# A change to a kernel

A Trainium2 kernel in raw Bass. Each change is traced through the code before it is run; then its result is given, and at the end why.

## The inputs

From the reference program:

~~~python
D_MODEL = 1024
BATCH = 1
SEQ = 1024
DEPTH = 2
EPS = 1e-6
PLE_DIM = 256
D_FF = 4 * D_MODEL
N_EVEN = (DEPTH + 1) // 2
N_ODD = DEPTH // 2
S5_WIDTH = D_MODEL // 2
S5_GROUP = 16
S5_GROUPS = S5_WIDTH // S5_GROUP
S5_STATE = 64
HG_WIDTH = D_MODEL // 2
HG_HEADS = 4
HG_DK = HG_WIDTH // HG_HEADS
HG_DV = HG_WIDTH // HG_HEADS
HG_CHUNK = 64
EVEN_IN = S5_WIDTH + 4 * HG_WIDTH
N_Q_HEADS = 16
N_KV_HEADS = 4
HEAD_DIM = D_MODEL // N_Q_HEADS
Q_PER_KV = N_Q_HEADS // N_KV_HEADS
WINDOW = 128
ATT_BLOCK = WINDOW
ODD_IN = (N_Q_HEADS + 2 * N_KV_HEADS) * HEAD_DIM
kernel_name = "hybrid_s5_hgrn2_swa_sink_trunk"
~~~

The reference program's inputs, by name, type and shape:

~~~text
x: float32 [1, 1024, 1024]
p: float32 [2, 1, 1024, 256]
mix_norm: float32 [2, 1024]
mlp_norm: float32 [2, 1024]
ple_norm: float32 [2, 1024]
final_norm: float32 [1024]
w_in_even: float32 [1, 1024, 2560]
w_out_even: float32 [1, 1024, 1024]
s5_lam_re: float32 [1, 32, 64]
s5_lam_im: float32 [1, 32, 64]
s5_log_dt: float32 [1, 32]
s5_b_re: float32 [1, 32, 64, 16]
s5_b_im: float32 [1, 32, 64, 16]
s5_c_re: float32 [1, 32, 16, 64]
s5_c_im: float32 [1, 32, 16, 64]
s5_d: float32 [1, 32, 16]
s5_w_glu: float32 [1, 512, 512]
s5_b_glu: float32 [1, 512]
hgrn_lb_logits: float32 [1, 512]
hgrn_norm: float32 [1, 4, 128]
w_qkv_odd: float32 [1, 1024, 1536]
w_o_odd: float32 [1, 1024, 1024]
attn_sinks: float32 [1, 16]
w_mlp_in: float32 [2, 1024, 4096]
w_mlp_out: float32 [2, 4096, 1024]
w_ple_up: float32 [2, 256, 1024]
w_ple_gate: float32 [2, 1024, 1024]
~~~

## The kernel

This version passes the check below. Parts that the changes do not touch are left out, as marked.

~~~python
from contextlib import ExitStack, contextmanager
import numpy as np
import concourse.bass as bass
from concourse import mybir
F32, F32R = mybir.dt.float32, mybir.dt.float32r
ALU, ACT = mybir.AluOpType, mybir.ActivationFunctionType
X = mybir.AxisListType.X
P = 128
D, T, FF, PLE = 1024, 1024, 4096, 256
KT = D // P
NB = T // P
HALF = 512
EPS = 1e-6
S5W, GRP, STATES = 512, 16, 64
GROUPS, PAIRS = 32, 16
L = 8
CH = T // L
HEADS = 4
LEVELS = [64, 32, 16, 8, 4, 2, 1]
HG_STEPS, AT_STEPS = 22, 36
QH, KVH, HD = 16, 4, 64
FAR = 1.0e32
CREDIT = 1
TWO_PI = 6.283185307179586
MAGIC = 12582912.0
SLAB = dict(u=0, heads=4, glu=20, out=22, mlp0=30, gate0=94, up0=102, qkv=104, wo=116, mlp1=124, gate1=188, up1=196)
UNIT = dict(u=0, heads=4, glu=20, out=24, mlp0=32, gate0=96, up0=104, qkv=112, wo=124, mlp1=132, gate1=196, up1=204)
ROW = dict(mix=0, mlp=16, ple=32, final=48, head_norm=56, b_glu=60, lb=64, d=68, lam_re=72, lam_im=88)
N_ROWS = 104
class Own:
    def __init__(self, eng, sem):
        self.eng, self.sem, self.n, self.taken = eng, sem, 0, 0
    def __call__(self, ins):
        ins.then_inc(self.sem, 1)
        self.n = self.n + 1
        self.taken += 1
        self.eng.wait_ge(self.sem, self.n)
    @contextmanager
    def loop(self, count, steps):
        base, outer = self.n, self.taken
        with self.eng.Fori(0, count) as i:
            self.n, self.taken = i * steps + base, 0
            yield i
        assert self.taken == steps, (self.taken, steps)
        self.n, self.taken = base + count * steps, outer + count * steps
def build(nc, a, out):
    ctx = ExitStack()
    base = 16512
    def at(name, shape, dt, offset):
        return nc.alloc_sbuf_tensor_at(name, shape, dt, offset=offset)
    K = 1024
    H_AT, XAH_AT, XAL_AT, XBH_AT, XBL_AT = (base + i * 32 * K for i in range(5))
    RAW_AT = base + 160 * K
    W_AT = RAW_AT + 8 * K
    MISC_AT = W_AT + 16 * K
    H = at("residual", [P, KT, T], F32, H_AT)
    XAh, XAl = at("x_hi", [P, KT, T], F32R, XAH_AT), at("x_lo", [P, KT, T], F32R, XAL_AT)
    XBh, XBl = at("mid_hi", [P, KT, T], F32R, XBH_AT), at("mid_lo", [P, KT, T], F32R, XBL_AT)
    RAW = at("w_raw", [P, 2, KT * P], F32, RAW_AT)
    WH, WL = at("w_hi", [P, 2, KT * P], F32R, W_AT), at("w_lo", [P, 2, KT * P], F32R, W_AT + 8 * K)
    RSTD = at("rstd", [P, T], F32, MISC_AT)
    ST = [at(f"stage{i}", [P, T], F32, MISC_AT + (1 + i) * 4 * K) for i in range(4)]
    SUMSQ, SQ = ST[3], ST[2]
    small_at = [MISC_AT + 20 * K]
    def small(name, shape):
        n = -(-int(np.prod(shape[1:])) * 4 // 32) * 32
        o = small_at[0]
        small_at[0] += n
        assert small_at[0] <= 229368, small_at[0]
        return at(name, shape, F32, o)
    ident, ones = small("identity", [P, P]), small("ones", [P, P])
    COLS = small("vectors", [P, N_ROWS])
    dist = small("distance", [P, 2 * P])
    sink, slope = small("sinks", [P, QH]), small("neg_slopes", [P, QH])
    log_dt = small("s5_log_dt", [P, GROUPS])
    keep, floor_ = small("one_minus_lb", [P, HEADS]), small("lb_floor", [P, HEADS])
    sm = small("softmax_stats", [P, 8, 4])
    phase = small("s5_phase", [P, 6, PAIRS])
    def col(name, i):
        return COLS[:, ROW[name] + i:ROW[name] + i + 1]
    U = at("s5_u", [P, GROUPS, CH], F32, H_AT)
    TOEP = at("s5_toeplitz", [P, GROUPS, P], F32, H_AT + 16 * K)
    EW = at("s5_end_weights", [P, PAIRS, 2, P], F32, XBH_AT)
    YS = at("s5_y_chunks", [P, GROUPS, CH], F32, XBH_AT)
    BA = at("s5_ba", [P, 2, PAIRS, L, GRP], F32, XBH_AT + 16 * K)
    GK = at("s5_kernel", [GRP, GROUPS, P], F32, XBH_AT + 16 * K)
    CR = at("s5_state", [P, 2, PAIRS, CH], F32, XBH_AT + 16 * K)
    ROT = at("s5_rotation", [P, 2, PAIRS, CH], F32, XBL_AT)
    CA = at("s5_ca", [P, 2, PAIRS, L, GRP], F32, XBL_AT + 16 * K)
    CROW = at("s5_c_rows", [P, 2, 2, P], F32, XBL_AT)
    BRAW = at("s5_b", [P, 2, PAIRS, GRP], F32, XBL_AT + 2 * K)
    BB = at("s5_bbar", [P, 2, PAIRS, GRP], F32, XBL_AT + 4 * K)
    C0 = at("s5_c", [P, 2, PAIRS, GRP], F32, XBL_AT + 6 * K)
    PW = at("s5_powers", [P, 2, PAIRS, L + 1], F32, XBL_AT + 8 * K)
    PR = at("s5_params", [P, 28, PAIRS], F32, XBL_AT + 10 * K)
    PT1 = at("s5_tmp", [P, 1024], F32, XBL_AT + 12 * K)
    YT = at("s5_y", [P, 4, T], F32, H_AT)
    UT = at("s5_ut", [P, 4, T], F32, H_AT + 16 * K)
    XS = at("x_tokens", [P, NB, D], F32, XBH_AT)
    ROWS = at("vector_rows", [N_ROWS, P], F32, MISC_AT + 4 * K)
    hg = XAH_AT
    FQIG = at("hg_fqig", [P, 4, T], F32, hg)
    LVL = at("hg_levels", [P, 7, T], F32, hg + 16 * K)
    BC = at("hg_cumulative", [P, T], F32, hg + 44 * K)
    KK = at("hg_k", [P, T], F32, hg + 48 * K)
    QB = at("hg_q_decayed", [P, T], F32, hg + 52 * K)
    KD = at("hg_k_decayed", [P, T], F32, hg + 56 * K)
    OUTH = at("hg_out", [P, T], F32, hg + 60 * K)
    MASK = at("hg_masks", [P, 8, P], F32, H_AT + 16 * K)
    MP = at("hg_masked", [P, 2, 8, P], F32, H_AT + 20 * K)
    VT = at("hg_v_tokens", [P, 2, P], F32, H_AT + 28 * K)
    KDT = at("hg_kd_tokens", [P, 2, P], F32, H_AT + 29 * K)
    AT = at("hg_att", [P, 2, P], F32, H_AT + 30 * K)
    SS = at("hg_state", [P, P], F32, H_AT + 31 * K)
    TA = at("hg_tmp_a", [P, T], F32, H_AT + 0)
    TB = at("hg_tmp_b", [P, T], F32, H_AT + 4 * K)
    TC = at("hg_tmp_c", [P, T], F32, H_AT + 8 * K)
    TD = at("hg_tmp_d", [P, T], F32, H_AT + 12 * K)
    AQ = at("at_q", [P, 2, T], F32, XAH_AT)
    AK = at("at_k", [P, T], F32, XAH_AT + 8 * K)
    AV = at("at_v", [HD, T], F32, XAH_AT + 12 * K)
    AVT = at("at_v_tokens", [P, NB, HD], F32, XAH_AT + 16 * K)
    BIAS = at("at_bias", [P, 4, 2 * P], F32, XAH_AT + 18 * K)
    SC = at("at_scores", [P, 2, 4, 2 * P], F32, XAH_AT + 22 * K)
    PT = at("at_probs_t", [P, 2, 2, 4, P], F32, XAL_AT)
    PTh, PTl = at("p_hi", [P, 2, T], F32R, XBH_AT), at("p_lo", [P, 2, T], F32R, XBH_AT + 8 * K)
    PIN = at("p_tokens", [P, NB, PLE], F32, XBH_AT + 16 * K)
    GATE = at("gate", [P, KT, T], F32, XBL_AT)
    OT = at("out_tokens", [P, 2, D], F32, XBL_AT)
    def dram(name, shape):
        return nc.dram_tensor(name, shape, F32, kind="Internal").ap()
# ... lines 132 to 135 left out
    qkv_dram = dram("qkv_dram", [12 * P, T])
    with ctx:
        PS = ctx.enter_context(nc.psum_tensor("ps", [P, 8, HALF], F32))
        ACC = [PS[:, 0:2, :], PS[:, 2:4, :]]
        def flat(ap):
            return ap.rearrange("p a b -> p (a b)")
        def sem(name):
            return ctx.enter_context(nc.semaphore(name))
# ... lines 144 to 150 left out
        hg_loaded hg_dve hg_act hg_pool hg_tr hg_tr_copied hg_lvl_done hg_lvl_read hg_att hg_o_done hg_o_copied
        hg_ds_done hg_state hg_y_ready
        hg_ss hg_ss_read hg_head_done dist_ready slopes_ready
        at_q_loaded at_vt_done at_vt_copied at_qk_done at_scored at_max at_exp at_den at_norm at_pt_done at_pt_copied at_o_done at_o_hi at_o_done_lo
        p_loaded p_tr p_hi p_ready gate_done fin_ready fin_tr fin_copied""".split()
        S = {n: sem(n) for n in names}
        w_loaded = [sem(f"w_loaded{i}") for i in range(2)]
        spilled = [sem(f"spilled{i}") for i in range(2)]
        x_loaded = [sem(f"x_loaded{i}") for i in range(NB)]
        out_stored = [sem(f"out_stored{i}") for i in range(2)]
        def free_of(u):
            if 4 <= u < 20:
                return S["acc_free_act"], u - 3
            return S["acc_free"], (u + 1 if u < 4 else u - 15)
        block = ctx.enter_context(nc.Block())
        @block.sync
        def _(sp):
            def load(b, need, src):
                if need is not None:
                    sp.wait_ge(S["w_ready"], need)
                dst = RAW[:, b, :].rearrange("p (k n) -> p k n", n=src.shape[-1])
                sp.dma_start(dst, src).then_inc(w_loaded[b], 16)
            def cols(w, c):
                return w[:, c].rearrange("(k p) n -> p k n", p=P)
# ... lines 175 to 178 left out
            def mlp(s0, i):
                w_in, w_out = a["w_mlp_in"][i], a["w_mlp_out"][i]
                with sp.Fori(0, 4) as c:
                    with sp.Fori(0, 4) as m:
                        for b in range(2):
                            load(b, c * 16 + m * 2 + (s0 + b - 1), cols(w_in, bass.ds(c * 1024 + m * 256 + b * P, P)))
                    with sp.Fori(0, 4) as m:
                        for b in range(2):
                            src = w_out[bass.ds(c * 1024, 1024), bass.ds(m * 256 + b * P, P)]
                            load(b, c * 16 + m * 2 + (s0 + 8 + b - 1), src.rearrange("(k p) n -> p k n", p=P))
# ... lines 189 to 193 left out
            for t in range(NB):
                sp.dma_start(XS[:, t, :], a["x"][0, t * P:(t + 1) * P, :]).then_inc(x_loaded[t], 16)
                if t in (1, 3):
                    b = (t - 1) // 2
# ... lines 198 to 209 left out
            for b in range(2):
                sp.wait_ge(spilled[b], 16 * 10)
            sp.wait_ge(S["acc_done"], 20)
            sp.dma_start(FQIG[:, :, :], fqig_dram[0:4 * P, :].rearrange("(j p) t -> p j t", p=P)).then_inc(S["hg_loaded"], 16)
            with sp.Fori(1, HEADS) as hd:
                sp.wait_ge(S["hg_head_done"], hd)
                src = fqig_dram[bass.ds(hd * 4 * P, 4 * P), :].rearrange("(j p) t -> p j t", p=P)
                sp.dma_start(FQIG[:, :, :], src).then_inc(S["hg_loaded"], 16)
            sp.wait_ge(S["hg_head_done"], HEADS)
            sp.wait_ge(S["h_spilled"], 16)
            sp.dma_start(H[:, :, :], h_dram.rearrange("(k p) t -> p k t", p=P)).then_inc(S["h_restored"], 16)
            with sp.Fori(1, 4) as i:
                for b in range(2):
# ... lines 223 to 227 left out
            w = a["w_o_odd"][0]
            for b in range(2):
                load(b, SLAB["wo"] + b - 1, cols(w, slice(b * P, (b + 1) * P)))
            with sp.Fori(0, KVH) as g:
                for b in range(2):
                    sp.wait_ge(spilled[b], 16 * 16)
                sp.wait_ge(S["at_vt_done"], g + CREDIT)
                sp.wait_ge(S["at_qk_done"], g * NB + CREDIT)
                sp.dma_start(AQ[:, :, :], qkv_dram[bass.ds(g * 256, 256), :].rearrange("(j p) t -> p j t", p=P)).then_inc(S["at_q_loaded"], 16)
                for r in range(2):
                    sp.dma_start(AK[r * HD:(r + 1) * HD, :], qkv_dram[bass.ds(g * HD + 1024, HD), :]).then_inc(S["at_q_loaded"], 16)
                sp.dma_start(AV[:, :], qkv_dram[bass.ds(g * HD + 1280, HD), :]).then_inc(S["at_q_loaded"], 16)
            with sp.Fori(1, 4) as i:
                for b in range(2):
                    load(b, i * 2 + (SLAB["wo"] + b - 1), cols(w, bass.ds(i * 256 + b * P, P)))
# ... lines 243 to 245 left out
            for n in range(NB):
                sp.wait_ge(S["fin_copied"], n + 1)
                sp.dma_start(out[0, n * P:(n + 1) * P, :], OT[:, n % 2, :]).then_inc(out_stored[n % 2], 16)
            for b in range(2):
                sp.wait_ge(out_stored[b], 16 * NB // 2)
        @block.gpsimd
        def _(pool):
# ... lines 253 to 265 left out
            def split(b, s, visit, used):
                pool.wait_ge(w_loaded[b], visit)
                if used is not None:
                    pool.wait_ge(S["acc_done"], used)
                pool.nop().then_inc(S["pool_passed"], 1)
                pool.tensor_copy(WH[:, b, :], RAW[:, b, :]).then_inc(S["w_hi_done"], 1)
                pool.wait_ge(S["w_hi_done"], s)
                pool.tensor_tensor(WL[:, b, :], RAW[:, b, :], WH[:, b, :].bitcast(F32), ALU.subtract).then_inc(S["w_ready"], 1)
            def one(s, used):
                split(s % 2, s + 1, 16 * (s // 2 + 1), used)
# ... lines 276 to 325 left out
            ups("up0", "qkv", 12)
            for s in range(SLAB["wo"], SLAB["wo"] + 2):
                one(s, s - SLAB["wo"] + UNIT["wo"] - 1)
            with pool.Fori(0, KVH) as g:
                for n in range(NB):
                    lo = P if n == 0 else 0
                    pr = SC[:, n % 2, :, lo:]
                    den = sm[:, 4 + n % 2, :].unsqueeze(2).to_broadcast([P, 4, 2 * P - lo])
                    pool.wait_ge(S["at_den"], g * NB + (n + 1))
                    pool.tensor_tensor(pr, pr, den, ALU.mult).then_inc(S["at_norm"], 1)
            with pool.Fori(1, 4) as i:
                for b in range(2):
# ... lines 338 to 342 left out
        def _(pe):
            for name in "hg_o_done at_vt_done at_qk_done at_pt_done".split():
                pe.nop().then_inc(S[name], CREDIT)
            def unit(acc, wh, wl, xh, xl, kts=KT, k0=0, ready=None):
                for k in range(kts):
                    if ready is not None:
# ... lines 349 to 356 left out
            def one(s, u, x, **kw):
                pe.wait_ge(S["w_ready"], s + 1)
                if u >= 2:
                    pe.wait_ge(*free_of(u - 2))
                unit(ACC[u % 2], whs[s % 2], wls[s % 2], *x, **kw)
# ... lines 362 to 367 left out
            XA, XB = (XAh, XAl), (XBh, XBl)
# ... lines 369 to 525 left out
            def mlp(name, norm, mid0):
                s, u = SLAB[name], UNIT[name]
                first_two(s, u, norm)
                run(s + 2, u + 2, 6, XA)
                def down_two(c):
                    for b in range(2):
                        pe.wait_ge(S["w_ready"], c * 16 + (s + 8 + b + 1))
                        pe.wait_ge(S["acc_free"], c * 16 + (free_of(u + 8)[1] + b - 2))
                        ready = (lambda k: (S["mid_ready"], c * 8 + (mid0 + k + 1))) if b == 0 else None
                        unit(ACC[b], whs[b], wls[b], *XB, ready=ready)
                def two(off, x):
                    for b in range(2):
                        pe.wait_ge(S["w_ready"], off + (s + b + 1))
                        pe.wait_ge(S["acc_free"], off + (free_of(u)[1] + b - 2))
                        unit(ACC[b], whs[b], wls[b], *x)
                with pe.Fori(0, 3) as c:
                    down_two(c)
                    with pe.Fori(0, 3) as m:
                        two(c * 16 + m * 2 + 10, XB)
                    with pe.Fori(0, 4) as m:
                        two(c * 16 + m * 2 + 16, XA)
                for b in range(2):
                    ready = (lambda k: (S["mid_ready"], mid0 + 24 + k + 1)) if b == 0 else None
                    one(s + 56 + b, u + 56 + b, XB, ready=ready)
                run(s + 58, u + 58, 6, XB)
            def embed(i, norm):
                s, u = SLAB[f"gate{i}"], UNIT[f"gate{i}"]
                first_two(s, u, norm)
                pe.wait_ge(S["p_loaded"], 16 * (i + 1))
                pe.wait_ge(S["ss_read"], norm + 1)
                for k in range(2):
                    for t in range(NB):
                        ins = pe.transpose(PS[:, 4 + 2 * k + t // 4, (t % 4) * P:(t % 4 + 1) * P],
                                           PIN[:, t, k * P:(k + 1) * P], ident[:, :])
                    ins.then_inc(S["p_tr"], 1)
                run(s + 2, u + 2, 6, XA)
                s, u = SLAB[f"up{i}"], UNIT[f"up{i}"]
                for n in range(2):
                    pe.wait_ge(S["w_ready"], s + n + 1)
                    wh = WH[:, n, :].rearrange("p (k n) -> p k n", n=HALF)
                    wl = WL[:, n, :].rearrange("p (k n) -> p k n", n=HALF)
                    if n == 0:
                        pe.wait_ge(S["p_ready"], 2 * (i + 1))
                    for j in range(4):
                        v = u + 4 * n + j
                        pe.wait_ge(*free_of(v - 2))
                        unit(ACC[v % 2], wh[:, :, j * P:(j + 1) * P], wl[:, :, j * P:(j + 1) * P], PTh, PTl, kts=2)
# ... lines 573 to 576 left out
            for u in (122, 123):
                pe.wait_ge(*free_of(u))
            pe.wait_ge(S["ss_read"], 4)
            with pe.Fori(0, KVH) as g:
                pe.wait_ge(S["at_q_loaded"], g * 64 + 64)
                pe.wait_ge(S["at_o_done_lo"], g * NB + CREDIT)
                pe.nop().then_inc(S["pe_passed"], 1)
                for n in range(NB):
                    ins = pe.transpose(PS[:, 3, n * HD:(n + 1) * HD], AV[:, n * P:(n + 1) * P], ident[0:HD, 0:HD])
                ins.then_inc(S["at_vt_done"], 1)
                pe.wait_ge(S["at_vt_copied"], g + 1)
                def scores(n):
                    lo = P if n == 0 else 0
                    b = n % 2
                    e = g * NB + n
                    pe.wait_ge(S["at_scored"], e + (CREDIT - 1)) if n >= 1 else pe.wait_ge(S["at_scored"], e + CREDIT)
                    for j in range(4):
                        rows = slice(HD * (j % 2), HD * (j % 2 + 1))
                        o = PS[:, 4 + 2 * b + j % 2, (j // 2) * 256 + lo:(j // 2 + 1) * 256]
                        ins = pe.matmul(o, AQ[rows, j // 2, n * P:(n + 1) * P],
                                        AK[rows, (n - 1) * P + lo:(n + 1) * P], start=True, stop=True)
                    ins.then_inc(S["at_qk_done"], 1)
                def outputs(n):
                    b = n % 2
                    e = g * NB + n
                    halves = (1,) if n == 0 else (0, 1)
                    pe.wait_ge(S["at_norm"], e + 1)
                    pe.wait_ge(S["at_pt_copied"], e + CREDIT)
                    for h in halves:
                        for j in range(4):
                            ins = pe.transpose(PS[:, h, j * P:(j + 1) * P], SC[:, b, j, h * P:(h + 1) * P], ident[:, :])
                    ins.then_inc(S["at_pt_done"], 1)
                    pe.wait_ge(S["at_pt_copied"], e + (1 + CREDIT))
                    pe.wait_ge(S["at_o_done_lo"], e + (CREDIT - 1)) if n >= 1 else pe.wait_ge(S["at_o_done_lo"], e + CREDIT)
                    for r in range(2):
                        for h in halves:
                            ins = pe.matmul(PS[HD * r:HD * (r + 1), 2 + b, 0:256], AVT[:, n - 1 + h, :],
                                            PT[:, b, h, 2 * r:2 * r + 2, :], start=(h == halves[0]), stop=(h == 1))
                    ins.then_inc(S["at_o_done"], 1)
                scores(0)
                for n in range(1, NB):
                    scores(n)
                    outputs(n - 1)
                outputs(NB - 1)
            pe.wait_ge(S["at_o_done_lo"], KVH * NB + CREDIT)
            one(SLAB["wo"], UNIT["wo"], XB)
            one(SLAB["wo"] + 1, UNIT["wo"] + 1, XB)
# ... lines 624 to 640 left out
        def _(act):
            for name in "hg_tr_copied hg_o_copied at_pt_copied".split():
                act.nop().then_inc(S[name], CREDIT)
            own = Own(act, S["act_step"])
            def fn(o, i, f, **kw):
                return act.activation(o, i, f, **kw)
# ... lines 647 to 649 left out
            def settle():
                act.nop().then_inc(S["act_passed"], 1)
            def rows(name, n, src):
                act.dma_start(ROWS[ROW[name]:ROW[name] + n, :], src).then_inc(S["rows_loaded"], 16)
            rows("mix", 16, a["mix_norm"].rearrange("i (k p) -> (i k) p", p=P))
# ... lines 655 to 662 left out
            rows("lam_im", 16, a["s5_lam_im"][0].rearrange("(q two) p -> q (two p)", two=2))
            act.dma_start(sink[:, :], a["attn_sinks"][0].unsqueeze(0).to_broadcast([P, QH])).then_inc(S["sinks_loaded"], 16)
            act.dma_start(log_dt[:, :], a["s5_log_dt"][0].unsqueeze(0).to_broadcast([P, GROUPS])).then_inc(S["s5_raw_loaded"], 16)
            for r, (b, c) in enumerate((("s5_b_re", "s5_c_re"), ("s5_b_im", "s5_c_im"))):
# ... lines 667 to 774 left out
            with own.loop(HEADS, 5) as hd:
# ... lines 776 to 812 left out
                settle()
                fn(XBh[:, bass.ds(hd + 4, 1), :].rearrange("p a t -> p (a t)"), TD[:, :], ACT.Copy).then_inc(S["mid_hi_done"], 1)
            finish(1, "mlp", 0)
            def hidden(u, m):
                act.wait_ge(S["acc_free"], u)
                own(fn(ST[1][:, :], ST[0][:, :], ACT.Square))
                settle()
                fn(XBh[:, bass.ds(m, 1), :].rearrange("p a t -> p (a t)"), ST[1][:, :], ACT.Copy).then_inc(S["mid_hi_done"], 1)
            def mlp(name, norm_after, gain, g0):
                f0 = free_of(UNIT[name])[1]
                start = own.n
                with act.Fori(0, 4) as c:
                    with act.Fori(0, 8) as m:
                        own.n = c * 8 + m + start
                        hidden(c * 16 + m + f0, m)
                own.n = start + 32
                finish(norm_after, gain, g0)
            def embed(i, norm, nroot, after):
                u0 = UNIT[f"gate{i}"]
                act.wait_ge(S["acc_done"], u0)
                act.dma_start(PIN[:, :, :], a["p"][i, 0].rearrange("(t p) e -> p t e", p=P)).then_inc(S["p_loaded"], 16)
                root(nroot)
                for m in range(KT):
                    act.wait_ge(S["acc_free"], free_of(u0)[1] + m)
                    fn(GATE[:, m, :], ST[m % 2][:, :], ACT.Sigmoid).then_inc(S["gate_done"], 1)
                    if m in (2, 3):
                        k = m - 2
                        act.wait_ge(S["p_tr"], 2 * i + k + 1)
                        fn(PTh[:, k, :], flat(PS[:, 4 + 2 * k:6 + 2 * k, :]), ACT.Copy).then_inc(S["p_hi"], 1)
                finish(*after)
            mlp("mlp0", 2, "ple", 0)
            embed(0, 2, 1, (3, "mix", 8))
            root(2)
            for u in range(12):
                act.wait_ge(S["acc_free"], free_of(UNIT["qkv"])[1] + u)
                act.dma_start(qkv_dram[u * P:(u + 1) * P, :], ST[u % 2][:, :]).then_inc(spilled[u % 2], 16)
            with act.Fori(0, KVH) as g:
                act.wait_ge(S["at_vt_done"], g + (1 + CREDIT))
                fn(AVT[:, :, :].rearrange("p n d -> p (n d)"), PS[:, 3, :], ACT.Copy).then_inc(S["at_vt_copied"], 1)
                def exps(n):
                    b, lo, e = n % 2, (P if n == 0 else 0), g * NB + n
                    act.wait_ge(S["at_max"], e + 1)
                    for j in range(4):
                        fn(SC[:, b, j, lo:], SC[:, b, j, lo:], ACT.Exp, bias=sm[:, b, j:j + 1], accum_out=sm[:, 2 + b, j:j + 1])
                    fn(sm[:, 6 + b, :], sm[:, 6 + b, :], ACT.Exp).then_inc(S["at_exp"], 1)
                def outs(n):
                    b, e = n % 2, g * NB + n
                    halves = slice(1, 2) if n == 0 else slice(0, 2)
                    act.wait_ge(S["at_pt_done"], e + (1 + CREDIT))
                    fn(PT[:, b, halves, :, :].rearrange("p h j t -> p (h j t)"),
                       PS[:, halves, :].rearrange("p h t -> p (h t)"), ACT.Copy).then_inc(S["at_pt_copied"], 1)
                    act.wait_ge(S["at_o_done"], e + 1)
                    settle()
                    fn(XBh[:, bass.ds(g * 2, 2), n * P:(n + 1) * P], PS[:, 2 + b, 0:256].rearrange("p (j t) -> p j t", t=P),
                       ACT.Copy).then_inc(S["at_o_hi"], 1)
                exps(0)
                for n in range(1, NB):
                    exps(n)
                    outs(n - 1)
                outs(NB - 1)
            finish(4, "mlp", 8)
            mlp("mlp1", 5, "ple", 8)
            embed(1, 5, 3, (6, "final", 0, False))
            root(4)
            for n in range(NB):
# ... lines 878 to 880 left out
                own(fn(OT[:, n % 2, :], PS[:, 4 + (2 * n) % 4:6 + (2 * n) % 4, :].rearrange("p a b -> p (a b)"), ACT.Copy))
                act.nop().then_inc(S["fin_copied"], 1)
        @block.vector
        def _(dve):
            for name in "hg_lvl_read hg_state hg_ss_read at_o_done_lo at_scored sq_used".split():
                dve.nop().then_inc(S[name], CREDIT)
            own = Own(dve, S["dve_step"])
            tt = dve.tensor_tensor
# ... lines 889 to 897 left out
            for _ in range(8):
                dve.nop().then_inc(S["h_ready"], 1)
            def tile(buf, m):
                return buf[:, m, :] if isinstance(m, int) else buf[:, bass.ds(m, 1), :].rearrange("p a t -> p (a t)")
            def add_squares(norm, m):
                dve.wait_ge(S["sq_done"], m + (8 * norm + 1))
                tt(SUMSQ[:, :], SUMSQ[:, :], SQ[:, :], ALU.add).then_inc(S["sq_used"], 1)
                dve.wait_ge(S["sq_used"], m + (8 * norm + 1 + CREDIT))
            def low(norm, m, g):
                dve.wait_ge(S["x_hi_done"], m + (8 * norm + 1))
                dve.scalar_tensor_tensor(tile(XAl, m), tile(H, m), COLS[:, bass.ds(m + g, 1)], tile(XAh, m).bitcast(F32),
                                         ALU.mult, ALU.subtract).then_inc(S["x_ready"], 1)
                add_squares(norm, m)
            def start_norm():
                own(dve.memset(SUMSQ[:, :], 0.0))
            def end_norm():
                dve.nop().then_inc(S["sumsq_ready"], 1)
            def variance(norm):
                dve.wait_ge(S["ss_done"], norm + 1)
# ... lines 917 to 1170 left out
            def mlp(name, norm, mid0, after):
                u0 = UNIT[name]
                f0 = free_of(u0)[1]
                def up(c):
                    with dve.Fori(0, 4) as i:
                        for b in range(2):
                            off = c * 16 + i * 2 + b
                            dve.wait_ge(S["acc_done"], off + (u0 + 1))
                            dve.tensor_scalar(ST[0][:, :], flat(ACC[b]), 0.0, None, ALU.max).then_inc(S["acc_free"], 1)
                            dve.wait_ge(S["mid_hi_done"], c * 8 + i * 2 + (mid0 + b + 1))
                            tt(tile(XBl, i * 2 + b), ST[1][:, :], tile(XBh, i * 2 + b).bitcast(F32), ALU.subtract).then_inc(S["mid_ready"], 1)
                def down(c):
                    base_ = own.n
                    with dve.Fori(0, 4) as i:
                        for b in range(2):
                            off = c * 16 + i * 2 + b
                            dve.wait_ge(S["acc_done"], off + (u0 + 9))
                            tt(ST[0][:, :], flat(ACC[b]), RSTD[:, :], ALU.mult).then_inc(S["acc_free"], 1)
                            dve.wait_ge(S["acc_free"], off + (f0 + 8))
                            h = tile(H, i * 2 + b)
                            own.n = c * 8 + i * 2 + (start + b)
                            own(tt(h, h, ST[0][:, :], ALU.add))
                with dve.Fori(0, 4) as i:
                    for b in range(2):
                        dve.wait_ge(S["acc_done"], i * 2 + (u0 + b + 1))
                        dve.tensor_scalar(ST[0][:, :], flat(ACC[b]), 0.0, None, ALU.max).then_inc(S["acc_free"], 1)
                        dve.wait_ge(S["mid_hi_done"], i * 2 + (mid0 + b + 1))
                        tt(tile(XBl, i * 2 + b), ST[1][:, :], tile(XBh, i * 2 + b).bitcast(F32), ALU.subtract).then_inc(S["mid_ready"], 1)
                dve.wait_ge(S["mid_ready"], mid0 + 8)
                rstd_squared(norm)
                start = own.n
                with dve.Fori(0, 3) as c:
                    down(c)
                    up(c + 1)
                own.n = start + 24
                residual(u0 + 56, *after, RSTD[:, :])
            def embed(i, norm, nroot, after, gain, last=False):
                u0 = UNIT[f"gate{i}"]
                rstd(norm, nroot)
                for m in range(KT):
                    dve.wait_ge(S["acc_done"], u0 + m + 1)
                    if m >= 2:
                        dve.wait_ge(S["gate_done"], 8 * i + m - 1)
                    tt(ST[m % 2][:, :], flat(ACC[m % 2]), RSTD[:, :], ALU.mult).then_inc(S["acc_free"], 1)
                    dve.wait_ge(S["acc_free"], free_of(u0)[1] + m)
                    if m in (2, 3):
                        k = m - 2
                        dve.wait_ge(S["p_hi"], 2 * i + k + 1)
                        tt(PTl[:, k, :], flat(PS[:, 4 + 2 * k:6 + 2 * k, :]), PTh[:, k, :].bitcast(F32), ALU.subtract).then_inc(S["p_ready"], 1)
                dve.wait_ge(S["gate_done"], 8 * i + 8)
                u0 = UNIT[f"up{i}"]
                start_norm()
                for m in range(KT):
                    dve.wait_ge(S["acc_done"], u0 + m + 1)
                    tt(ST[0][:, :], flat(ACC[m % 2]), GATE[:, m, :], ALU.mult).then_inc(S["acc_free"], 1)
                    dve.wait_ge(S["acc_free"], free_of(u0)[1] + m)
                    tt(H[:, m, :], H[:, m, :], ST[0][:, :], ALU.add).then_inc(S["h_ready"], 1)
                    if last:
                        add_squares(after, m)
                    else:
                        low(after, m, ROW[gain[0]] + gain[1])
                end_norm()
# ... lines 1233 to 1237 left out
            for u in range(12):
                dve.wait_ge(S["acc_done"], UNIT["qkv"] + u + 1)
                dve.wait_ge(spilled[u % 2], 16 * (10 + u // 2))
                tt(ST[u % 2][:, :], flat(ACC[u % 2]), RSTD[:, :], ALU.mult).then_inc(S["acc_free"], 1)
            dve.wait_ge(S["dist_ready"], 1)
            dve.wait_ge(S["slopes_ready"], 1)
            dve.wait_ge(S["sinks_loaded"], 16)
            with own.loop(KVH, AT_STEPS) as g:
                dve.wait_ge(S["at_q_loaded"], g * 64 + 64)
                for j in range(4):
                    own(dve.tensor_scalar(BIAS[:, j, :], dist[:, :], slope[:, bass.ds(g * 4 + (0, 2, 1, 3)[j], 1)], None, ALU.mult))
                def score(n):
                    b, lo, e = n % 2, (P if n == 0 else 0), g * NB + n
                    sc = SC[:, b, :, lo:]
                    dve.wait_ge(S["at_qk_done"], e + (1 + CREDIT))
                    dve.wait_ge(S["at_pt_done"], e + (CREDIT - 1)) if n >= 1 else dve.wait_ge(S["at_pt_done"], e + CREDIT)
                    ps = PS[:, 4 + 2 * b:6 + 2 * b, :].rearrange("p a (j s) -> p (a j) s", j=2)[:, :, lo:]
                    dve.scalar_tensor_tensor(sc, ps, HD ** -0.5, BIAS[:, :, lo:], ALU.mult, ALU.add).then_inc(S["at_scored"], 1)
                    dve.wait_ge(S["at_scored"], e + (1 + CREDIT))
                    own(dve.tensor_reduce(sm[:, b, :], sc, X, ALU.max))
                    sk = sink[:, bass.ds(g * 4, 4)].rearrange("p (j r) -> p r j", r=2)
                    mx, ex = (sm[:, i, :].rearrange("p (r j) -> p r j", r=2) for i in (b, 6 + b))
                    own(tt(mx, mx, sk, ALU.max))
                    own(tt(ex, sk, mx, ALU.subtract))
                    dve.tensor_scalar(sm[:, b, :], sm[:, b, :], -1.0, None, ALU.mult).then_inc(S["at_max"], 1)
                def denominators(n):
                    b, e = n % 2, g * NB + n
                    dve.wait_ge(S["at_exp"], e + 1)
                    own(tt(sm[:, 4 + b, :], sm[:, 2 + b, :], sm[:, 6 + b, :], ALU.add))
                    dve.reciprocal(sm[:, 4 + b, :], sm[:, 4 + b, :]).then_inc(S["at_den"], 1)
                def outs(n):
                    b, e = n % 2, g * NB + n
                    dve.wait_ge(S["at_o_hi"], e + 1)
                    t = slice(n * P, (n + 1) * P)
                    tt(XBl[:, bass.ds(g * 2, 2), t], PS[:, 2 + b, 0:256].rearrange("p (j t) -> p j t", t=P),
                       XBh[:, bass.ds(g * 2, 2), t].bitcast(F32), ALU.subtract).then_inc(S["at_o_done_lo"], 1)
                score(0)
                for n in range(1, NB):
                    score(n)
                    denominators(n - 1)
                    if n >= 2:
                        outs(n - 2)
                denominators(NB - 1)
                outs(NB - 2)
                outs(NB - 1)
            residual(UNIT["wo"], 4, ("mlp", 8), None)
            mlp("mlp1", 4, 44, (5, ("ple", 8)))
            embed(1, 5, 3, 6, None, last=True)
# ... lines 1286 to 1288 left out
_SHAPES = dict(
# ... lines 1290 to 1296 left out
def kernel(**inputs):
# ... lines 1298 to 1301 left out
    a = {n: nc.dram_tensor(f"{n}_in", shape, F32, kind="ExternalInput").ap() for n, shape in _SHAPES.items()}
    out = nc.dram_tensor("out", (1, T, D), F32, kind="ExternalOutput").ap()
# ... lines 1304 to 1306 left out
~~~

## The check

Each version is built for the chip and then run in the instruction-level simulator with its race detector on. The run must end, and the outputs must be finite and agree with the reference within bounds. A version can fail by a data race, a semaphore race, a deadlock, NaN or inf, wrong values, a read of memory that it has not written, or a refusal by the build. The simulator fills memory that was never written with NaN and refuses most reads of bytes that still belong to an earlier tile. The race detector takes semaphore waits and drains, with what follows from them, as order. Queue order serves between TensorE's matmuls and transposes, except in the row-tile case below; on another engine it does not order a compute instruction's write after an earlier compute instruction's read, whatever the distance. It also counts as data races, when nothing orders them, two engines on one PSUM bank and 32-partition quadrant, reads included; two matmuls from different row tiles of one tiling mode into one bank and quadrant; and two Pool instructions in which different Q7 cores both read or both write the same 16 partitions, the cores being counted from each operand's start partition. A wait on an engine's compute instruction covers its earlier compute instructions. Most reads of SBUF or PSUM bytes last written under another tensor's name are refused, padding included.

## Change 1, to the kernel above

~~~diff
--- before.py
+++ after.py
@@ -17,8 +17,11 @@
 CH = T // L
 HEADS = 4
 LEVELS = [64, 32, 16, 8, 4, 2, 1]
-HG_STEPS, AT_STEPS = 22, 36
+HG_STEPS, AT_STEPS = 22, 72
 QH, KVH, HD = 16, 4, 64
+BODY = 2 * NB
+AHEAD = 3
+RING = 4
 FAR = 1.0e32
 CREDIT = 1
 TWO_PI = 6.283185307179586
@@ -74,7 +77,7 @@
     sink, slope = small("sinks", [P, QH]), small("neg_slopes", [P, QH])
     log_dt = small("s5_log_dt", [P, GROUPS])
     keep, floor_ = small("one_minus_lb", [P, HEADS]), small("lb_floor", [P, HEADS])
-    sm = small("softmax_stats", [P, 8, 4])
+    sm = small("softmax_stats", [P, 4, RING, 4])
     phase = small("s5_phase", [P, 6, PAIRS])
     def col(name, i):
         return COLS[:, ROW[name] + i:ROW[name] + i + 1]
@@ -116,13 +119,13 @@
     TB = at("hg_tmp_b", [P, T], F32, H_AT + 4 * K)
     TC = at("hg_tmp_c", [P, T], F32, H_AT + 8 * K)
     TD = at("hg_tmp_d", [P, T], F32, H_AT + 12 * K)
-    AQ = at("at_q", [P, 2, T], F32, XAH_AT)
-    AK = at("at_k", [P, T], F32, XAH_AT + 8 * K)
-    AV = at("at_v", [HD, T], F32, XAH_AT + 12 * K)
-    AVT = at("at_v_tokens", [P, NB, HD], F32, XAH_AT + 16 * K)
-    BIAS = at("at_bias", [P, 4, 2 * P], F32, XAH_AT + 18 * K)
-    SC = at("at_scores", [P, 2, 4, 2 * P], F32, XAH_AT + 22 * K)
-    PT = at("at_probs_t", [P, 2, 2, 4, P], F32, XAL_AT)
+    AQ = at("at_q", [P, 2, 2, T], F32, XAH_AT)
+    AK = at("at_k", [P, 2, T], F32, XAH_AT + 16 * K)
+    AV = at("at_v", [HD, 2, T], F32, XAH_AT + 24 * K)
+    AVT = at("at_v_tokens", [P, 2, NB, HD], F32, XAL_AT)
+    BIAS = at("at_bias", [P, 2, 4, 2 * P], F32, XAL_AT + 4 * K)
+    SC = at("at_scores", [P, RING, 4, 2 * P], F32, XAL_AT + 12 * K)
+    PT = at("at_probs_t", [P, 2, 4, P], F32, XAL_AT + 28 * K)
     PTh, PTl = at("p_hi", [P, 2, T], F32R, XBH_AT), at("p_lo", [P, 2, T], F32R, XBH_AT + 8 * K)
     PIN = at("p_tokens", [P, NB, PLE], F32, XBH_AT + 16 * K)
     GATE = at("gate", [P, KT, T], F32, XBL_AT)
@@ -151,12 +154,13 @@
         hg_loaded hg_dve hg_act hg_pool hg_tr hg_tr_copied hg_lvl_done hg_lvl_read hg_att hg_o_done hg_o_copied
         hg_ds_done hg_state hg_y_ready
         hg_ss hg_ss_read hg_head_done dist_ready slopes_ready
-        at_q_loaded at_vt_done at_vt_copied at_qk_done at_scored at_max at_exp at_den at_norm at_pt_done at_pt_copied at_o_done at_o_hi at_o_done_lo
+        at_vt_done at_vt_copied at_qk_done at_scored at_max at_exp at_den at_norm at_pt_done at_pt_copied at_o_done at_o_hi at_o_done_lo
         p_loaded p_tr p_hi p_ready gate_done fin_ready fin_tr fin_copied""".split()
         S = {n: sem(n) for n in names}
         w_loaded = [sem(f"w_loaded{i}") for i in range(2)]
         spilled = [sem(f"spilled{i}") for i in range(2)]
         x_loaded = [sem(f"x_loaded{i}") for i in range(NB)]
+        at_loaded = [sem(f"at_loaded{i}") for i in range(2)]
         out_stored = [sem(f"out_stored{i}") for i in range(2)]
         def free_of(u):
             if 4 <= u < 20:
@@ -228,15 +232,19 @@
             w = a["w_o_odd"][0]
             for b in range(2):
                 load(b, SLAB["wo"] + b - 1, cols(w, slice(b * P, (b + 1) * P)))
-            with sp.Fori(0, KVH) as g:
-                for b in range(2):
-                    sp.wait_ge(spilled[b], 16 * 16)
-                sp.wait_ge(S["at_vt_done"], g + CREDIT)
-                sp.wait_ge(S["at_qk_done"], g * NB + CREDIT)
-                sp.dma_start(AQ[:, :, :], qkv_dram[bass.ds(g * 256, 256), :].rearrange("(j p) t -> p j t", p=P)).then_inc(S["at_q_loaded"], 16)
+            for b in range(2):
+                sp.wait_ge(spilled[b], 16 * 16)
+            for g in range(KVH):
+                par = g % 2
+                if g >= 2:
+                    sp.wait_ge(S["at_vt_done"], g - 1 + CREDIT)
+                    sp.wait_ge(S["at_qk_done"], (g - 1) * NB + CREDIT)
+                q = qkv_dram[g * 256:(g + 1) * 256, :].rearrange("(j p) t -> p j t", p=P)
+                sp.dma_start(AQ[:, par, :, :], q).then_inc(at_loaded[par], 16)
                 for r in range(2):
-                    sp.dma_start(AK[r * HD:(r + 1) * HD, :], qkv_dram[bass.ds(g * HD + 1024, HD), :]).then_inc(S["at_q_loaded"], 16)
-                sp.dma_start(AV[:, :], qkv_dram[bass.ds(g * HD + 1280, HD), :]).then_inc(S["at_q_loaded"], 16)
+                    k = qkv_dram[1024 + g * HD:1024 + (g + 1) * HD, :]
+                    sp.dma_start(AK[r * HD:(r + 1) * HD, par, :], k).then_inc(at_loaded[par], 16)
+                sp.dma_start(AV[:, par, :], qkv_dram[1280 + g * HD:1280 + (g + 1) * HD, :]).then_inc(at_loaded[par], 16)
             with sp.Fori(1, 4) as i:
                 for b in range(2):
                     load(b, i * 2 + (SLAB["wo"] + b - 1), cols(w, bass.ds(i * 256 + b * P, P)))
@@ -326,12 +334,12 @@
             ups("up0", "qkv", 12)
             for s in range(SLAB["wo"], SLAB["wo"] + 2):
                 one(s, s - SLAB["wo"] + UNIT["wo"] - 1)
-            with pool.Fori(0, KVH) as g:
-                for n in range(NB):
-                    lo = P if n == 0 else 0
-                    pr = SC[:, n % 2, :, lo:]
-                    den = sm[:, 4 + n % 2, :].unsqueeze(2).to_broadcast([P, 4, 2 * P - lo])
-                    pool.wait_ge(S["at_den"], g * NB + (n + 1))
+            with pool.Fori(0, KVH // 2) as gp:
+                for i in range(BODY):
+                    lo = P if i % NB == 0 else 0
+                    pr = SC[:, i % RING, :, lo:]
+                    den = sm[:, 2, i % RING, :].unsqueeze(2).to_broadcast([P, 4, 2 * P - lo])
+                    pool.wait_ge(S["at_den"], gp * BODY + (i + 1))
                     pool.tensor_tensor(pr, pr, den, ALU.mult).then_inc(S["at_norm"], 1)
             with pool.Fori(1, 4) as i:
                 for b in range(2):
@@ -577,47 +585,54 @@
             for u in (122, 123):
                 pe.wait_ge(*free_of(u))
             pe.wait_ge(S["ss_read"], 4)
-            with pe.Fori(0, KVH) as g:
-                pe.wait_ge(S["at_q_loaded"], g * 64 + 64)
-                pe.wait_ge(S["at_o_done_lo"], g * NB + CREDIT)
-                pe.nop().then_inc(S["pe_passed"], 1)
-                for n in range(NB):
-                    ins = pe.transpose(PS[:, 3, n * HD:(n + 1) * HD], AV[:, n * P:(n + 1) * P], ident[0:HD, 0:HD])
-                ins.then_inc(S["at_vt_done"], 1)
-                pe.wait_ge(S["at_vt_copied"], g + 1)
-                def scores(n):
+            with pe.Fori(0, KVH // 2) as gp:
+                def after(name, i):
+                    pe.wait_ge(S[name], gp * BODY + (max(i + 1, 0) + CREDIT))
+                def v_tokens(i):
+                    par = i // NB
+                    pe.wait_ge(at_loaded[par], gp * 64 + 64)
+                    after("at_o_done_lo", i - AHEAD - 2)
+                    pe.nop().then_inc(S["pe_passed"], 1)
+                    for n in range(NB):
+                        ins = pe.transpose(PS[:, 3, n * HD:(n + 1) * HD], AV[:, par, n * P:(n + 1) * P], ident[0:HD, 0:HD])
+                    ins.then_inc(S["at_vt_done"], 1)
+                def scores(i):
+                    par, n, b = i // NB, i % NB, i % 2
                     lo = P if n == 0 else 0
-                    b = n % 2
-                    e = g * NB + n
-                    pe.wait_ge(S["at_scored"], e + (CREDIT - 1)) if n >= 1 else pe.wait_ge(S["at_scored"], e + CREDIT)
+                    after("at_scored", i - 2)
                     for j in range(4):
                         rows = slice(HD * (j % 2), HD * (j % 2 + 1))
                         o = PS[:, 4 + 2 * b + j % 2, (j // 2) * 256 + lo:(j // 2 + 1) * 256]
-                        ins = pe.matmul(o, AQ[rows, j // 2, n * P:(n + 1) * P],
-                                        AK[rows, (n - 1) * P + lo:(n + 1) * P], start=True, stop=True)
+                        ins = pe.matmul(o, AQ[rows, par, j // 2, n * P:(n + 1) * P],
+                                        AK[rows, par, (n - 1) * P + lo:(n + 1) * P], start=True, stop=True)
                     ins.then_inc(S["at_qk_done"], 1)
-                def outputs(n):
-                    b = n % 2
-                    e = g * NB + n
-                    halves = (1,) if n == 0 else (0, 1)
-                    pe.wait_ge(S["at_norm"], e + 1)
-                    pe.wait_ge(S["at_pt_copied"], e + CREDIT)
-                    for h in halves:
+                def transposes(i):
+                    pe.wait_ge(S["at_norm"], gp * BODY + (i + 1))
+                    after("at_pt_copied", i - 1)
+                    for h in ((1,) if i % NB == 0 else (0, 1)):
                         for j in range(4):
-                            ins = pe.transpose(PS[:, h, j * P:(j + 1) * P], SC[:, b, j, h * P:(h + 1) * P], ident[:, :])
+                            ins = pe.transpose(PS[:, h, j * P:(j + 1) * P], SC[:, i % RING, j, h * P:(h + 1) * P], ident[:, :])
                     ins.then_inc(S["at_pt_done"], 1)
-                    pe.wait_ge(S["at_pt_copied"], e + (1 + CREDIT))
-                    pe.wait_ge(S["at_o_done_lo"], e + (CREDIT - 1)) if n >= 1 else pe.wait_ge(S["at_o_done_lo"], e + CREDIT)
+                def outputs(i):
+                    par, n, b = i // NB, i % NB, i % 2
+                    after("at_pt_copied", i)
+                    after("at_o_done_lo", i - 2)
                     for r in range(2):
-                        for h in halves:
-                            ins = pe.matmul(PS[HD * r:HD * (r + 1), 2 + b, 0:256], AVT[:, n - 1 + h, :],
-                                            PT[:, b, h, 2 * r:2 * r + 2, :], start=(h == halves[0]), stop=(h == 1))
+                        for h in ((1,) if n == 0 else (0, 1)):
+                            ins = pe.matmul(PS[HD * r:HD * (r + 1), 2 + b, 0:256], AVT[:, par, n - 1 + h, :],
+                                            PT[:, h, 2 * r:2 * r + 2, :], start=(h == 0 or n == 0), stop=(h == 1))
                     ins.then_inc(S["at_o_done"], 1)
-                scores(0)
-                for n in range(1, NB):
-                    scores(n)
-                    outputs(n - 1)
-                outputs(NB - 1)
+                for i in range(BODY + AHEAD):
+                    if i >= AHEAD:
+                        transposes(i - AHEAD)
+                    if i < BODY:
+                        if i % NB == 0:
+                            v_tokens(i)
+                        scores(i)
+                    if i % NB == 0 and i < BODY:
+                        pe.wait_ge(S["at_vt_copied"], gp * 2 + (i // NB + 1))
+                    if i >= AHEAD:
+                        outputs(i - AHEAD)
             pe.wait_ge(S["at_o_done_lo"], KVH * NB + CREDIT)
             one(SLAB["wo"], UNIT["wo"], XB)
             one(SLAB["wo"] + 1, UNIT["wo"] + 1, XB)
@@ -846,30 +861,36 @@
             for u in range(12):
                 act.wait_ge(S["acc_free"], free_of(UNIT["qkv"])[1] + u)
                 act.dma_start(qkv_dram[u * P:(u + 1) * P, :], ST[u % 2][:, :]).then_inc(spilled[u % 2], 16)
-            with act.Fori(0, KVH) as g:
-                act.wait_ge(S["at_vt_done"], g + (1 + CREDIT))
-                fn(AVT[:, :, :].rearrange("p n d -> p (n d)"), PS[:, 3, :], ACT.Copy).then_inc(S["at_vt_copied"], 1)
-                def exps(n):
-                    b, lo, e = n % 2, (P if n == 0 else 0), g * NB + n
-                    act.wait_ge(S["at_max"], e + 1)
+            with act.Fori(0, KVH // 2) as gp:
+                def v_copy(par):
+                    act.wait_ge(S["at_vt_done"], gp * 2 + (par + 1 + CREDIT))
+                    fn(AVT[:, par, :, :].rearrange("p n d -> p (n d)"), PS[:, 3, :], ACT.Copy).then_inc(S["at_vt_copied"], 1)
+                def exps(i):
+                    s, lo = i % RING, (P if i % NB == 0 else 0)
+                    act.wait_ge(S["at_max"], gp * BODY + (i + 1))
                     for j in range(4):
-                        fn(SC[:, b, j, lo:], SC[:, b, j, lo:], ACT.Exp, bias=sm[:, b, j:j + 1], accum_out=sm[:, 2 + b, j:j + 1])
-                    fn(sm[:, 6 + b, :], sm[:, 6 + b, :], ACT.Exp).then_inc(S["at_exp"], 1)
-                def outs(n):
-                    b, e = n % 2, g * NB + n
-                    halves = slice(1, 2) if n == 0 else slice(0, 2)
-                    act.wait_ge(S["at_pt_done"], e + (1 + CREDIT))
-                    fn(PT[:, b, halves, :, :].rearrange("p h j t -> p (h j t)"),
+                        fn(SC[:, s, j, lo:], SC[:, s, j, lo:], ACT.Exp, bias=sm[:, 0, s, j:j + 1], accum_out=sm[:, 1, s, j:j + 1])
+                    fn(sm[:, 3, s, :], sm[:, 3, s, :], ACT.Exp).then_inc(S["at_exp"], 1)
+                def probs(i):
+                    halves = slice(1, 2) if i % NB == 0 else slice(0, 2)
+                    act.wait_ge(S["at_pt_done"], gp * BODY + (i + 1 + CREDIT))
+                    fn(PT[:, halves, :, :].rearrange("p h j t -> p (h j t)"),
                        PS[:, halves, :].rearrange("p h t -> p (h t)"), ACT.Copy).then_inc(S["at_pt_copied"], 1)
-                    act.wait_ge(S["at_o_done"], e + 1)
+                def out_high(i):
+                    n = i % NB
+                    act.wait_ge(S["at_o_done"], gp * BODY + (i + 1))
                     settle()
-                    fn(XBh[:, bass.ds(g * 2, 2), n * P:(n + 1) * P], PS[:, 2 + b, 0:256].rearrange("p (j t) -> p j t", t=P),
-                       ACT.Copy).then_inc(S["at_o_hi"], 1)
-                exps(0)
-                for n in range(1, NB):
-                    exps(n)
-                    outs(n - 1)
-                outs(NB - 1)
+                    fn(XBh[:, bass.ds(gp * 4 + 2 * (i // NB), 2), n * P:(n + 1) * P],
+                       PS[:, 2 + i % 2, 0:256].rearrange("p (j t) -> p j t", t=P), ACT.Copy).then_inc(S["at_o_hi"], 1)
+                for i in range(BODY + AHEAD + 1):
+                    if i > AHEAD:
+                        out_high(i - AHEAD - 1)
+                    if i % NB == 0 and i < BODY:
+                        v_copy(i // NB)
+                    if AHEAD <= i < BODY + AHEAD:
+                        probs(i - AHEAD)
+                    if i < BODY:
+                        exps(i)
             finish(4, "mlp", 8)
             mlp("mlp1", 5, "ple", 8)
             embed(1, 5, 3, (6, "final", 0, False))
@@ -1242,44 +1263,46 @@
             dve.wait_ge(S["dist_ready"], 1)
             dve.wait_ge(S["slopes_ready"], 1)
             dve.wait_ge(S["sinks_loaded"], 16)
-            with own.loop(KVH, AT_STEPS) as g:
-                dve.wait_ge(S["at_q_loaded"], g * 64 + 64)
-                for j in range(4):
-                    own(dve.tensor_scalar(BIAS[:, j, :], dist[:, :], slope[:, bass.ds(g * 4 + (0, 2, 1, 3)[j], 1)], None, ALU.mult))
-                def score(n):
-                    b, lo, e = n % 2, (P if n == 0 else 0), g * NB + n
-                    sc = SC[:, b, :, lo:]
-                    dve.wait_ge(S["at_qk_done"], e + (1 + CREDIT))
-                    dve.wait_ge(S["at_pt_done"], e + (CREDIT - 1)) if n >= 1 else dve.wait_ge(S["at_pt_done"], e + CREDIT)
+            with own.loop(KVH // 2, AT_STEPS) as gp:
+                def bias(par):
+                    dve.wait_ge(at_loaded[par], gp * 64 + 64)
+                    for s, j in enumerate((0, 2, 1, 3)):
+                        own(dve.tensor_scalar(BIAS[:, par, s, :], dist[:, :], slope[:, bass.ds(gp * 8 + (4 * par + j), 1)], None, ALU.mult))
+                def score(i):
+                    par, s, lo = i // NB, i % RING, (P if i % NB == 0 else 0)
+                    sc = SC[:, s, :, lo:]
+                    dve.wait_ge(S["at_qk_done"], gp * BODY + (i + 1 + CREDIT))
+                    dve.wait_ge(S["at_pt_done"], gp * BODY + (max(i - RING + 1, 0) + CREDIT))
+                    b = i % 2
                     ps = PS[:, 4 + 2 * b:6 + 2 * b, :].rearrange("p a (j s) -> p (a j) s", j=2)[:, :, lo:]
-                    dve.scalar_tensor_tensor(sc, ps, HD ** -0.5, BIAS[:, :, lo:], ALU.mult, ALU.add).then_inc(S["at_scored"], 1)
-                    dve.wait_ge(S["at_scored"], e + (1 + CREDIT))
-                    own(dve.tensor_reduce(sm[:, b, :], sc, X, ALU.max))
-                    sk = sink[:, bass.ds(g * 4, 4)].rearrange("p (j r) -> p r j", r=2)
-                    mx, ex = (sm[:, i, :].rearrange("p (r j) -> p r j", r=2) for i in (b, 6 + b))
+                    dve.scalar_tensor_tensor(sc, ps, HD ** -0.5, BIAS[:, par, :, lo:], ALU.mult, ALU.add).then_inc(S["at_scored"], 1)
+                    dve.wait_ge(S["at_scored"], gp * BODY + (i + 1 + CREDIT))
+                    own(dve.tensor_reduce(sm[:, 0, s, :], sc, X, ALU.max))
+                    sk = sink[:, bass.ds(gp * 8 + 4 * par, 4)].rearrange("p (j r) -> p r j", r=2)
+                    mx, ex = (sm[:, k, s, :].rearrange("p (r j) -> p r j", r=2) for k in (0, 3))
                     own(tt(mx, mx, sk, ALU.max))
                     own(tt(ex, sk, mx, ALU.subtract))
-                    dve.tensor_scalar(sm[:, b, :], sm[:, b, :], -1.0, None, ALU.mult).then_inc(S["at_max"], 1)
-                def denominators(n):
-                    b, e = n % 2, g * NB + n
-                    dve.wait_ge(S["at_exp"], e + 1)
-                    own(tt(sm[:, 4 + b, :], sm[:, 2 + b, :], sm[:, 6 + b, :], ALU.add))
-                    dve.reciprocal(sm[:, 4 + b, :], sm[:, 4 + b, :]).then_inc(S["at_den"], 1)
-                def outs(n):
-                    b, e = n % 2, g * NB + n
-                    dve.wait_ge(S["at_o_hi"], e + 1)
-                    t = slice(n * P, (n + 1) * P)
-                    tt(XBl[:, bass.ds(g * 2, 2), t], PS[:, 2 + b, 0:256].rearrange("p (j t) -> p j t", t=P),
-                       XBh[:, bass.ds(g * 2, 2), t].bitcast(F32), ALU.subtract).then_inc(S["at_o_done_lo"], 1)
-                score(0)
-                for n in range(1, NB):
-                    score(n)
-                    denominators(n - 1)
-                    if n >= 2:
-                        outs(n - 2)
-                denominators(NB - 1)
-                outs(NB - 2)
-                outs(NB - 1)
+                    dve.tensor_scalar(sm[:, 0, s, :], sm[:, 0, s, :], -1.0, None, ALU.mult).then_inc(S["at_max"], 1)
+                def denominators(i):
+                    s = i % RING
+                    dve.wait_ge(S["at_exp"], gp * BODY + (i + 1))
+                    own(tt(sm[:, 2, s, :], sm[:, 1, s, :], sm[:, 3, s, :], ALU.add))
+                    dve.reciprocal(sm[:, 2, s, :], sm[:, 2, s, :]).then_inc(S["at_den"], 1)
+                def out_low(i):
+                    n = i % NB
+                    dve.wait_ge(S["at_o_hi"], gp * BODY + (i + 1))
+                    t, heads = slice(n * P, (n + 1) * P), bass.ds(gp * 4 + 2 * (i // NB), 2)
+                    tt(XBl[:, heads, t], PS[:, 2 + i % 2, 0:256].rearrange("p (j t) -> p j t", t=P),
+                       XBh[:, heads, t].bitcast(F32), ALU.subtract).then_inc(S["at_o_done_lo"], 1)
+                for i in range(BODY + AHEAD + 1):
+                    if i < BODY:
+                        if i % NB == 0:
+                            bias(i // NB)
+                        score(i)
+                    if 1 <= i <= BODY:
+                        denominators(i - 1)
+                    if i > AHEAD:
+                        out_low(i - AHEAD - 1)
             residual(UNIT["wo"], 4, ("mlp", 8), None)
             mlp("mlp1", 4, 44, (5, ("ple", 8)))
             embed(1, 5, 3, 6, None, last=True)
~~~

### Trace

1. Hunks, in order.
- Constants: `AT_STEPS` 36 to 72, plus `BODY = 16`, `AHEAD = 3`, `RING = 4`.
- `sm` becomes `[P, 4, RING, 4]`: row 0 max, 1 sum, 2 denominator, 3 sink term.
- SBUF: AQ, AK, AV get two halves in the XAH region. AVT, BIAS (two halves), SC (four slots) and PT (one slot) go to XAL.
- Semaphores: `at_q_loaded` is replaced by `at_loaded[0..1]`.
- SP: a Python loop over g, prefetching two groups.
- Pool: a body of 16, SC slot `i % RING`.
- PE: a body of 16; outputs trail scores by 3. Banks 0/1 hold transposes, 2/3 outputs, 3 also v tokens, 4..7 scores.
- Act: `v_copy`, `exps`, `probs`, `out_high` skewed.
- DVE: `bias`, `score`, `denominators`, `out_low` skewed.

2. Space. XAH: AQ 2·2·1024·4 = 16 KiB, AK 8 KiB at 16, AV 8 KiB at 24, ending at 32. XAL: AVT 4 KiB, BIAS 8 KiB at 4..12, SC 16 KiB at 12..28, PT 4 KiB at 28..32. Nothing overlaps. Small area: MISC_AT = 16512 + 184·1024 = 204928, so it starts at 225408. Adding 512+512+416+1024+64+64+128+32+32 gives 228192; `sm` 256 gives 228448; phase 384 gives 228832, below 229368. It fits.

3. `AT_STEPS`: `own` is called 2·4 times in `bias`, 3·16 in `score`, 1·16 in `denominators`: 8+48+16 = 72. The assertion holds, with base 72 per trip.

4. Does anything still use the XA bytes when the new names are first written? SP waits `spilled[b] >= 256`, hence the final qkv stores, hence DVE's evacuations after `acc_done`, hence PE's reads of XAh and XAl. DVE writes BIAS (XAL) after `at_loaded` and its own twelve `acc_done` waits. SC is written by DVE later, AVT after `at_vt_done`, PT after `at_pt_done`. The `at_vt_done`/`at_qk_done` waits dropped for g = 0 were met by CREDIT alone, so they ordered nothing. Each name is written before it is read: for i%8 == 0 only the upper half of SC and `h = 1` of PT are written, and transposes and outputs use only those.

5. Can increments of different loads meet one wait on `at_loaded`? g = 0 gives 64 on semaphore 0, and g = 2 gives 64 more. SP issues g = 2 after `at_vt_done >= 2` and `at_qk_done >= 9`. The first means PE is past its wait for 64; the second means scores(7) finished, which needed `at_scored` of score(5), so DVE's `bias(0)` is past its wait. For g = 3, `at_vt_done >= 3` and `at_qk_done >= 17` do the same for semaphore 1. Those also prove AQ/AK of the half read eight times and AV transposed. The two in-flight groups have separate semaphores, as the Trainium skill's DMA page asks for transfers in flight together.

6. SC ring. score(i) waits `at_pt_done >= gp*16 + max(i-3,0) + 1`, that is transposes 0..i-4. At i = 4: 1+1, transposes(0) done. At i = 15: 12+1, transposes(11). At gp = 1, i = 0: 17, all of the earlier body. Transposes(i-4) followed `at_norm`, which followed act's exp, so no reader or writer of slot i%4 remains. `sm` rows 0, 1 and 3: `denominators(i-4)` waited `at_exp`, and its add is closed by `own`. Row 2 is read by Pool; the `at_pt_done` wait implies that Pool finished.

7. PT has one slot now. Does probs(i) overwrite what outputs(i-1) still reads? Act's step i+3 runs `out_high(i-1)` first, waiting `at_o_done >= gp*16 + i`, then `probs(i)`. So outputs(i-1) completed. At gp = 1, i = 0, step 19 of the prior body waited `at_o_done` 16. `out_high` closes this.

8. Bank 3 carries v tokens and odd outputs. v_tokens(8) comes after outputs(4) on PE; the latest odd one is outputs(3). `after("at_o_done_lo", 3)` is gp*16 + 4 + 1: DVE has read output 3, and act before it. outputs(5) comes at the end of step 8, behind `at_vt_copied >= gp*2 + 2`. At i = 0, index -5 gives gp*16 + 1, the full previous body. No collision with act's copy or DVE's read.

9. Other banks. scores(i) waits `at_scored` for i-2: at i = 2, 1+1; at i = 0 and 1, the prior body. Row tiles 0..63 and 64..127 go to banks 4+2b and 5+2b as `j % 2`, so different row tiles never share a bank. Transposes(i) wait `at_pt_copied` for i-1. outputs(i) wait `at_o_done_lo` for i-2. Accumulation: n = 0 has start on h = 1; otherwise start on h = 0 and continue on h = 1, with the two r halves in separate quadrants. Flags are right.

10. AVT halves: act rewrites half 0 at gp = 1 after `at_vt_done`, whose transposes come after all outputs of gp = 0 on PE and their `at_o_done_lo` wait. BIAS half 0 is rewritten after each `at_scored` was awaited by DVE, so the read precedes the write.

11. Cycles? PE step i needs norm(i-3): Pool, DVE step i-2, exp(i-3) at act step i-3. Act step i needs outputs(i-4) (PE step i-1), transposes(i-3) (PE step i), max(i) (DVE step i). DVE step i needs scores(i), transposes(i-4) from PE step i-1, exp(i-1), `out_high(i-4)` at act step i. PE outputs(i-3) needs probs(i-3) at act step i, which precedes `exps(i)`, and `out_low(i-5)` from DVE step i-1.
At step 8: v_tokens(8) needs `out_low(3)` (DVE step 7); act does `out_high(4)`, whose output PE issued at step 7, then `v_copy(1)`, then probs(5). PE waits `at_vt_copied`, then probs(5). It advances. The drain to i = 19 finishes before gp = 1. No cycle.

12. Values. Head columns gp*4 + 2·par equal the old g*2; slope gp*8 + 4·par + (0,2,1,3) equals the old g*4 order; sink offset likewise. All eight XBh/XBl tiles are written. `pe_passed` gets 4 and `act_passed` 32 increments, as before. PE's closing wait of 33 counts 32 plus CREDIT.

13. Operands. Pool touches only SBUF; den broadcasts [P,4] to [P,4,w]. All SBUF operands step partitions through dim 0. The `pe`, `act` and `dve` names `after`, `probs`, `bias` are local definitions. `finish` and `residual` are partly left out, but they follow attention and their use of XA comes after wo's accumulation.

14. Weighing: no fault was found. The riskiest new access is the single PT slot, closed by `out_high` waiting `at_o_done` ahead of `probs`; next is bank 3 at i = 8, closed by `after("at_o_done_lo", i - AHEAD - 2)`. The forecast is a pass, with residual doubt over the left-out lines.

Verdict before the run: it passes the check (chance of passing: 88 in 100).

### Result

The version passed the check.

## Why change 1 passed

A near version deadlocked:

~~~text
DeadlockException: Deadlock detected!
simulate(): machine quiescent with 8 timeline(s) still parked — deadlock:
  Core 0: PE waits for DVE, DVE waits for PE.
  The program has branches, so an instruction said to be still to come may never run.
  Core 0: PE is stuck at I-4476 (EventSemaphore, just before kernel.py:597): at_o_done_lo (Sem192) is 5 and must be >= 6. DVE I-9229 (TensorTensor, kernel.py:1295) adds 1 on each pass of its loop, and DVE is stuck in that loop at I-9389; 15 more instructions would add to it.
[cut]
~~~

From that version to this one:

~~~diff
--- before.py
+++ after.py
@@ -592,5 +592,5 @@
                     par = i // NB
                     pe.wait_ge(at_loaded[par], gp * 64 + 64)
-                    after("at_o_done_lo", i - AHEAD - 1)
+                    after("at_o_done_lo", i - AHEAD - 2)
                     pe.nop().then_inc(S["pe_passed"], 1)
                     for n in range(NB):
~~~

The tightest place is bank 3, shared by odd outputs and the v tokens. `v_tokens(8)` must not overwrite an output still being read, yet it runs on PE before `scores(8)`.

By then PE has issued outputs up to `outputs(4)`. That one is in bank 2, since `b = i % 2`; the last in bank 3 is `outputs(3)`. `after("at_o_done_lo", i - AHEAD - 2)` gives index 3 at i = 8, so in the first body the wait is for 4 + CREDIT = 5. `out_low(3)` reaches that in DVE step 7, which does not need `scores(8)`.

The near version's `i - AHEAD - 1` asks for index 4, value 6, matching the message: "at_o_done_lo (Sem192) is 5 and must be >= 6". `out_low(4)` is in DVE step 8, behind `score(8)`. That waits for `at_qk_done` 10, which only `scores(8)` supplies, and PE issues it after `v_tokens(8)`. DVE's exact wait is cut from the message, so this one is likely.

The deciding rule comes from the code: a wait may ask only for increments that do not depend on later work of the waiting queue. Index 3 is the latest that avoids the cycle and the earliest that covers bank 3's last reader.

The trace in hindsight. Steps 8 and 11 decided it: step 8 gives `gp*16 + 4 + 1` for the bank 3 wait, and step 11 places `out_low(3)` in DVE step 7, before `scores(8)` is needed. The recount agrees with both, and with the 72 steps, the 228832 bytes and the `at_loaded` values. The pass settles, for the simulator, the PT slot of step 7 and the two semaphores of step 5. Steps 13 and 14 kept a doubt over left-out lines of `finish` and `residual`; the run met no fault there. Nothing was run on a chip.

To carry over. When a software pipeline is skewed across engines and a PSUM bank is reused, compute each added wait at the trip where the bank changes hands: it must cover the bank's last reader, yet ask for nothing that depends on work the waiting engine has still to issue.
